# A change to a kernel

A Trainium2 kernel in Tile. Each change is traced through the code before it is run; then its result is given, and at the end why.

## The inputs

From the reference program:

~~~python
D_MODEL = 1024
BATCH = 1
SEQ = 256
DEPTH = 2
HEAD_DIM = 64
HEADS_PER_GROUP = D_MODEL // (2 * HEAD_DIM)
ATTN_GROUPS = ((128, 1), (512, 4), (2048, 16))
N_GROUPS = len(ATTN_GROUPS)
N_ATTN_HEADS = N_GROUPS * HEADS_PER_GROUP
GROUP_WIDTH = HEADS_PER_GROUP * HEAD_DIM
ATTN_OUT = GROUP_WIDTH
BLOCK = 128
REL_BUCKETS = 32
REL_MAX_DIST = 2048
NEG = -1e30
SSM_WIDTH = D_MODEL // 2
SSM_GROUP = 16
SSM_GROUPS = SSM_WIDTH // SSM_GROUP
SSM_STATE = 64
DT_MIN = 1e-3
DT_MAX = 1e-1
D_FF = 2816
QKV_COLS = 3 * N_GROUPS * GROUP_WIDTH
IN_COLS = QKV_COLS + SSM_WIDTH + 2 * D_MODEL
N_MOD = 9
EPS = 1e-6
kernel_name = "hybrid_dilated_attn_s5_macaron_adaln"
_drawn_inputs = setup_inputs
def setup_inputs(seed: int = 0) -> dict:
    key = jax.random.key(seed)
    ks = jax.random.split(key, 26)
    f32 = jnp.float32
    def nrm(k, shape, scale):
        return jax.random.normal(k, shape, f32) * scale
    G, P = SSM_GROUPS, SSM_STATE
    return {
        'x': nrm(ks[0], (BATCH, SEQ, D_MODEL), 1.0),
        'c': nrm(ks[1], (BATCH, D_MODEL), 1.0),
        'w_ada': nrm(ks[2], (DEPTH, D_MODEL, N_MOD * D_MODEL), 0.5 * D_MODEL ** -0.5),
        'b_ada': nrm(ks[3], (DEPTH, N_MOD * D_MODEL), 0.02),
        'norm_ffn1': 1.0 + nrm(ks[4], (DEPTH, D_MODEL), 0.05),
        'w_ffn1_in': nrm(ks[5], (DEPTH, D_MODEL, 2 * D_FF), D_MODEL ** -0.5),
        'w_ffn1_out': nrm(ks[6], (DEPTH, D_FF, D_MODEL), D_FF ** -0.5),
        'norm_mix': 1.0 + nrm(ks[7], (DEPTH, D_MODEL), 0.05),
        'w_in': nrm(ks[8], (DEPTH, D_MODEL, IN_COLS), D_MODEL ** -0.5),
        'rel_bias': nrm(ks[9], (REL_BUCKETS, N_ATTN_HEADS), 0.5),
        'lam_re': -0.5 + nrm(ks[10], (DEPTH, G, P), 0.01),
        'lam_im': jnp.tile(math.pi * jnp.arange(P, dtype=f32), (DEPTH, G, 1)),
        'log_dt': jax.random.uniform(ks[11], (DEPTH, G), f32, math.log(DT_MIN), math.log(DT_MAX)),
        'b_re': nrm(ks[12], (DEPTH, G, P, SSM_GROUP), (2 * SSM_GROUP) ** -0.5),
        'b_im': nrm(ks[13], (DEPTH, G, P, SSM_GROUP), (2 * SSM_GROUP) ** -0.5),
        'c_re': nrm(ks[14], (DEPTH, G, SSM_GROUP, P), SSM_STATE ** -0.5),
        'c_im': nrm(ks[15], (DEPTH, G, SSM_GROUP, P), SSM_STATE ** -0.5),
        'd_skip': nrm(ks[16], (DEPTH, G, SSM_GROUP), 1.0),
        'w_glu': nrm(ks[17], (DEPTH, SSM_WIDTH, 2 * D_MODEL), SSM_WIDTH ** -0.5),
        'w_attn_proj': nrm(ks[18], (DEPTH, ATTN_OUT, D_MODEL), ATTN_OUT ** -0.5),
        'w_out': nrm(ks[19], (DEPTH, D_MODEL, D_MODEL), D_MODEL ** -0.5),
        'norm_ffn2': 1.0 + nrm(ks[20], (DEPTH, D_MODEL), 0.05),
        'w_ffn2_in': nrm(ks[21], (DEPTH, D_MODEL, 2 * D_FF), D_MODEL ** -0.5),
        'w_ffn2_out': nrm(ks[22], (DEPTH, D_FF, D_MODEL), D_FF ** -0.5),
        'final_norm': 1.0 + nrm(ks[23], (D_MODEL,), 0.05),
    }
def setup_inputs(seed=0):
    import zlib
    import numpy as np
    out = dict(_drawn_inputs(seed))
    spreads = {}
    factors = {'b_ada': 2.945,
     'norm_ffn1': 5.343,
     'norm_mix': 7.953,
     'rel_bias': 2.725,
     'lam_re': 64.0,
     'lam_im': 56.288,
     'log_dt': 64.0,
     'b_re': 64.0,
     'b_im': 64.0,
     'c_re': 64.0,
     'c_im': 64.0,
     'norm_ffn2': 5.115}
    for name, (base, spread) in spreads.items():
        noise = np.random.default_rng([zlib.crc32(name.encode()), seed]).standard_normal(out[name].shape)
        drawn = base * np.exp(spread * noise) if base else spread * noise
        out[name] = __import__('jax').numpy.asarray(drawn.astype(out[name].dtype))
    for name, factor in factors.items():
        out[name] = (out[name] * factor).astype(out[name].dtype)
    return out
~~~

## The kernel

This version passes the check below. Parts that the changes do not touch are left out, as marked.

~~~python
import math
from contextlib import ExitStack
import numpy as np
import concourse.bass as bass
import concourse.tile as tile
from concourse import mybir
from concourse._compat import with_exitstack
F32 = mybir.dt.float32
F32R = mybir.dt.float32r
I32 = mybir.dt.int32
AF = mybir.ActivationFunctionType
ALU = mybir.AluOpType
E = mybir.EngineType
PSUM = bass.MemoryType.PSUM
DRAM = bass.MemoryType.DRAM
D = 1024
S = 256
L = 2
DFF = 2816
NH = 8
NG = 3
KC = D // 128
FC = DFF // 128
EPS = 1e-6
NEG = -1e30
GROUPS = ((128, 1), (512, 4), (2048, 16))
BLOCKS = ((0, -1), (0, 0), (1, 0), (2, 0), (0, 1))
NB = len(BLOCKS)
RAW = 4
NHB = 7
M0 = 6
X0 = 12, 19, 31, 37
def spread(nw, na):
    o = []
    for i in range(nw):
        o.append("w")
        o += ["a"] * ((i + 1) * na // nw - i * na // nw)
    return o
ADA_IN = (12, None, 12, 12, None, 4)
ADA_OUT = (2, None, 1, 6, None, 0)
ADA_MIX = (None, 10, None, None, 5, None)
BOOT = 8
GPS = 0
MIX0, MIXN = 16, 18
EARLY = 4
SOON = 100
J0 = 2, 0
J2 = 3, 1
NZ = 6
NATIVE = ()
UNITS = 33, 38, 33
def plan_units():
# ... lines 53 to 71 left out
    return order, n["w"], n["a"]
def ada_chunks(gi):
    o = [(0, 0), (0, 1)] if gi == 0 else [((gi - 1) // 3, 3 * ((gi - 1) % 3) + 2)]
    if 0 < gi < 3 * L:
        o += [(gi // 3, 3 * (gi % 3)), (gi // 3, 3 * (gi % 3) + 1)]
    return o
def permutation():
    i = np.arange(S)
    return 2 * (i % 128) + i // 128
@with_exitstack
def trunk(ctx, tc, xT, cv, par, ssmp, cst, emat, tbl, wada, wpk, bmat, cmat, out):
    nc = tc.nc
    V, A, G, T, SY = nc.vector, nc.scalar, nc.gpsimd, nc.tensor, nc.sync
    order, NW, NA = plan_units()
    base = ctx.enter_context(tc.tile_pool(name="base", bufs=1))
    ring = ctx.enter_context(tc.tile_pool(name="ring", bufs=1))
    pp = ctx.enter_context(tc.tile_pool(name="pp", bufs=8, space=PSUM))
    dr = ctx.enter_context(tc.tile_pool(name="dr", bufs=1, space=DRAM))
    tmp = ctx.enter_context(tc.tile_pool(name="tmp", bufs=2))
    def bank(name):
        return pp.tile([128, 512], F32, tag="ps", name=name)
# ... lines 93 to 101 left out
    def pump(lim=len(order)):
        while state["dma"] < lim and state["dma"] < state["low"] + RAW:
            kind, i = order[state["dma"]]
            t = ring.tile([128, 2048], F32, tag="raw", bufs=RAW, name="raw")
            SY.dma_start(out=t, in_=(wpk if kind == "w" else wada)[i])
            raw[(kind, i)] = t
            state["dma"] += 1
    def finish(u):
        state["done"].add(pos[u])
        while state["low"] in state["done"]:
            state["low"] += 1
        pump()
    def take_ada():
        while state["ada"] >= 8 and state["low"] < len(order) and order[state["low"]][0] == "a":
            ada_unit()
    def split_one(low=None):
# ... lines 118 to 128 left out
        if 3 <= i < BOOT:
            hi, lo = (boot.tile([128, 8, 128], F32R, name=f"w{n}{i}") for n in ("hi", "lo"))
        else:
            hi = ring.tile([128, 8, 128], F32R, tag="hi", bufs=NHB, name="whi")
            lo = ring.tile([128, 8, 128], F32R, tag="lo", bufs=NHB, name="wlo")
        A.copy(out=hi.rearrange("p a b -> p (a b)"), in_=src)
# ... lines 135 to 141 left out
    def look():
        lim = min(state["half"] + NHB, len(parts))
        while state["split"] < lim and ("w", parts[state["split"]] // 2) in raw:
            split_one()
    def half(ahead=True):
        i = state["half"]
        if ahead:
            look()
        assert i in halves, (i, state["split"], state["dma"], state["low"], order[state["low"]])
        state["half"] += 1
        return halves.pop(i)
    def several(n):
        i = state["half"]
        state["half"] += n
        return [halves.pop(i + j) for j in range(n)]
    cur = [None, 0]
    def wtile():
        if cur[0] is None or cur[1] == 8:
            cur[0], cur[1] = half(), 0
        k = cur[1]
        cur[1] += 1
        return cur[0][0][:, k, :], cur[0][1][:, k, :]
    def mm3(ps, wh, wl, x, start, stop):
        T.matmul(ps, lhsT=wh, rhs=x[:, 0], start=start, stop=False)
        T.matmul(ps, lhsT=wh, rhs=x[:, 1], start=False, stop=False)
        T.matmul(ps, lhsT=wl, rhs=x[:, 1], start=False, stop=stop)
    def mm2(ps, wh, wl, x, start, stop):
        T.matmul(ps, lhsT=wh, rhs=x.rearrange("p a b -> p (a b)"), start=start, stop=False)
        T.matmul(ps[:, :S], lhsT=wl, rhs=x[:, 1], start=False, stop=stop)
    def mmt(ps, x, t, wh, wl, start, stop):
        sl = slice(128 * t, 128 * t + 128)
        T.matmul(ps, lhsT=x[:, 0, sl], rhs=wh, start=start, stop=False)
        T.matmul(ps, lhsT=x[:, 1, sl], rhs=wh, start=False, stop=False)
        T.matmul(ps, lhsT=x[:, 1, sl], rhs=wl, start=False, stop=stop)
    def block512(name, x, n, tock):
        ps = [bank(name) for t in range(2)]
        for h in range(n // 2):
            wh, wl = (w.rearrange("p (a b) c -> p a (b c)", a=2) for w in half())
            for t in range(2):
                for k in (2 * h, 2 * h + 1):
                    mmt(ps[t], x[k], t, wh[:, k % 2], wl[:, k % 2], k == 0, k == n - 1)
            tock()
        return ps
    def mmz(ps, wh, wl, z, start, stop):
        T.matmul(ps, lhsT=wh, rhs=z[:, 1], start=start, stop=False)
        T.matmul(ps, lhsT=wh, rhs=z[:, 0], start=False, stop=False)
        T.matmul(ps, lhsT=wl, rhs=z[:, 0], start=False, stop=stop)
    cs = base.tile([128, 385], F32, name="cs")
    prm = base.tile([128, 208], F32, name="prm")
    cb = base.tile([128, D], F32, name="cb")
    xt = base.tile([128, KC, S], F32, name="xt")
    xs = [xt[:, k, :] for k in range(KC)]
    prep_ctx = ExitStack()
    prep = prep_ctx.enter_context(tc.tile_pool(name="prep", bufs=1))
    ssp = prep.tile([128, 96], F32, name="ssp")
    A.dma_start(out=cb[0:1], in_=cv)
# ... lines 198 to 203 left out
    ident = cs[:, 0:128]
# ... lines 205 to 209 left out
    one = prep.tile([1, 128], F32, name="one")
    V.memset(one, 1.0)
    cpi = base.tile([128, 2], F32, name="cpi")
# ... lines 213 to 216 left out
    def ada_unit():
# ... lines 218 to 220 left out
        gi = agrp["gi"]
        if agrp["c"] == 0:
            agrp["m"] = base.tile([128, 24], F32, name="mods", tag="mods", bufs=3)
# ... lines 224 to 241 left out
    def scale_of(sc, norm):
        s = base.tile([128, 8], F32, name="nscale", tag="nscale", bufs=2)
        V.scalar_tensor_tensor(out=s, in0=sc, scalar=1.0, in1=norm, op0=ALU.add, op1=ALU.mult)
        return s
    MU, AD, SU = ALU.mult, ALU.add, ALU.subtract
    def ts(o, i, s1, op0, s2=None, op1=None):
        if op1 is None:
            V.tensor_scalar(out=o, in0=i, scalar1=s1, scalar2=None, op0=op0)
        else:
            V.tensor_scalar(out=o, in0=i, scalar1=s1, scalar2=s2, op0=op0, op1=op1)
    def tt(o, a, b, op):
        V.tensor_tensor(out=o, in0=a, in1=b, op=op)
    def stt(o, a, s, b, op0, op1):
        V.scalar_tensor_tensor(out=o, in0=a, scalar=s, in1=b, op0=op0, op1=op1)
    stat = {}
    def stat_sq(k):
        t = tmp.tile([128, S], F32, name="sq", tag="sqa" if k == 0 else "sh", bufs=1 if k == 0 else 3)
        A.activation(out=t, in_=xs[k], func=AF.Square)
        stat[k] = t
        if k == 0:
            stat["acc"] = t
    def stat_add(k):
        if k > 0:
            V.tensor_tensor(out=stat["acc"], in0=stat["acc"], in1=stat.pop(k), op=ALU.add)
    def soon(fn):
        def run(*args):
            with tc.high_priority(offset=SOON):
                return fn(*args)
        return run
    @soon
    def stat_mm(*more):
        accs = [stat["acc"], *more]
        stat["ps"] = bank("stat")
        for t in range(2):
            for n, acc in enumerate(accs):
                T.matmul(stat["ps"][:, t:t + 1], lhsT=acc[:, 128 * t:128 * t + 128], rhs=ones, start=n == 0,
                         stop=n == len(accs) - 1)
    @soon
    def rstd_start():
        ms, mh = (tmp.tile([128, 2], F32, name=n, tag=n, bufs=1) for n in ("ms", "mh"))
        i0 = tmp.tile([128, 2], I32, name="ri", tag="ri", bufs=1)
# ... lines 283 to 286 left out
        for n in range(3):
            tn = [tmp.tile([128, 1], F32, name="rt", tag="rt", bufs=4) for c in range(2)]
            yn = [tmp.tile([128, 1], F32, name="rn", tag="rn", bufs=4) for c in range(2)]
# ... lines 290 to 296 left out
    def rstd_spread(ys):
        ps = bank("rstd")
        for t in range(2):
            T.matmul(ps[:, 128 * t:128 * t + 128], lhsT=ys[t].to_broadcast([128, 128]), rhs=ident,
                     start=True, stop=True)
        return ps[:, :S]
    def split_act(src, hi, lo):
        A.copy(out=hi, in_=src)
        V.tensor_sub(out=lo, in0=src, in1=hi)
    def part_tile(k):
        return base.tile([128, 2, S], F32R, name=f"hx{k}", tag=f"hx{k}")
    def h_tiles(r, scale, shift, hx):
        def first(k):
            t = tmp.tile([128, S], F32, name="hn", tag="sh", bufs=3)
            if k % 2:
                stt(t, xs[k], scale[:, k:k + 1], r, MU, MU)
            else:
                tt(t, xs[k], r, MU)
            return t
        t = first(0)
        for k in range(KC):
# ... lines 318 to 320 left out
            if k % 2:
                A.activation(out=hi, in_=t, func=AF.Identity, bias=b)
            else:
                A.activation(out=t, in_=t, func=AF.Identity, scale=scale[:, k:k + 1], bias=b)
                A.copy(out=hi, in_=t)
            n = first(k + 1) if k + 1 < KC else None
            if k % 2:
                stt(lo, t, b, hi, AD, SU)
            else:
                tt(lo, t, hi, SU)
            t = n
            yield
    @soon
    def add_to_x(k, ps, gate):
        for h in (1, 0):
            stt(xs[k], ps[:, h * S:h * S + S], gate[:, k:k + 1], xs[k], MU, AD)
    NLT = L * 16
    def small(name, n=NLT, dt=F32):
        return base.tile([128, n], dt, name=name)
    MAGIC = 12582912.0
    LN2H = float(np.float32(0.693359375))
    LN2L = math.log(2.0) - 0.693359375
    def gts(o, i, s1, op0, s2=None, op1=None):
        if op1 is None:
            G.tensor_scalar(out=o, in0=i, scalar1=s1, scalar2=None, op0=op0)
        else:
            G.tensor_scalar(out=o, in0=i, scalar1=s1, scalar2=s2, op0=op0, op1=op1)
    def gtt(o, a, b, op):
        G.tensor_tensor(out=o, in0=a, in1=b, op=op)
    def gstt(o, a, s, b, op0, op1):
        t = base.tile([128, NLT], F32, name="gst", tag="gst", bufs=2)
        gts(t, a, s, op0)
        gtt(o, t, b, op1)
    def emit_exp(o, x, pool):
        n = NLT
        k = pool.tile([128, n], F32, name="e0", tag="e0")
        r = pool.tile([128, n], F32, name="e1", tag="e1")
        p = pool.tile([128, n], F32, name="e2", tag="e2")
        ki = pool.tile([128, n], I32, name="e3", tag="e3")
        k2 = pool.tile([128, n], F32, name="e4", tag="e4")
# ... lines 361 to 381 left out
    def ssm_params(pool):
        lre, lim, ldt = ssp[:, 0:32], ssp[:, 32:64], ssp[:, 64:96]
        def tl(nm):
            return pool.tile([128, NLT], F32, name=nm, tag=nm)
# ... lines 386 to 392 left out
        V.reciprocal(out=iden, in_=den)
# ... lines 394 to 397 left out
        def trunc(v, bits):
            m, e = math.frexp(v)
            return math.ldexp(math.floor(m * 2 ** bits) / 2 ** bits, e)
# ... lines 401 to 444 left out
    wd = dr.tile([NH, NB, 256], F32, name="wd")
    tabd = [[dr.tile([128, 2, S], F32, name=f"tab{l}_{s}") for s in range(16)] for l in range(L)]
    def table_side(l, pool):
        def turns(s):
            c = 16 * l + s
            p = pool.tile([128, S], F32, name="tp", tag="tp", bufs=3)
            q = pool.tile([128, S], F32, name="tq", tag="tq", bufs=2)
            b = pool.tile([128, S], F32, name="tr", tag="tr", bufs=1)
            A.activation(out=p, in_=tvec, func=AF.Copy, scale=fhi[:, c:c + 1])
            A.activation(out=q, in_=tvec, func=AF.Copy, scale=flo[:, c:c + 1])
            gts(b, p, -0.125, AD, MAGIC, AD)
            gts(b, b, MAGIC, SU)
            gtt(p, p, b, SU)
            gtt(p, p, q, AD)
            return p
        ns = {}
        for s in range(18):
# ... lines 462 to 464 left out
            if s >= 2:
                n = ns.pop(s - 2)
                tab = pool.tile([128, 2, S], F32, name="tb", tag="tb", bufs=2)
# ... lines 468 to 472 left out
    def gate_of(sub):
        g = base.tile([128, 8], F32, name="gate", tag="gate", bufs=2)
        ts(g, mod[sub + 1][:, 0:8], 0.5, MU)
        return g
    def pre_of(sub):
        m = mod[sub]
        return scale_of(m[:, 16:24], norms[sub]), m[:, 8:16]
    def make_next(sub, pool):
        if sub == 3 * L:
            return None
        scale, shift = pre_of(sub)
        if sub in NATIVE:
            z = pool.tile([128, KC, S + 2], F32, name="z")
            A.copy(out=z[:, :, S:S + 2], in_=shift.unsqueeze(2).to_broadcast([128, KC, 2]))
            return scale, shift, z
        z = pool.tile([128, KC, 2, S + 2], F32R, name="z")
        sh2 = shift.unsqueeze(2).to_broadcast([128, KC, 2])
        A.copy(out=z[:, :, 0, S:S + 2], in_=sh2)
        tt(z[:, :, 1, S:S + 2], sh2, z[:, :, 0, S:S + 2], SU)
        return scale, shift, z
    def z_act(k, nx):
        def scaled():
            if nx:
                o = nx[2][:, k, 0, :S] if len(nx[2].shape) == 4 else nx[2][:, k, :S]
                A.activation(out=o, in_=xs[k], func=AF.Copy, scale=nx[0][:, k:k + 1])
        if k < KC - 1:
            scaled()
        stat_sq(k)
        if k == KC - 1:
            scaled()
    def z_dve(k, nx):
        stat_add(k)
        if nx and len(nx[2].shape) == 4:
            stt(nx[2][:, k, 1, :S], xs[k], nx[0][:, k:k + 1], nx[2][:, k, 0, :S], MU, SU)
    @soon
    def after_x(k, nx):
        if k > 0:
            z_act(k - 1, nx)
        if k > 1:
            z_dve(k - 2, nx)
        if k == KC - 1:
            z_act(k, nx)
            z_dve(k - 1, nx)
            if nx:
                z_dve(k, nx)
            else:
                stat_mm(stat[k])
        if not nx:
            for j in [k - 1] * (k > 0) + [k] * (k == KC - 1):
                A.activation(out=xs[j], in_=xs[j], func=AF.Copy, scale=norms[6][:, j:j + 1])
    side = []
    def tick():
        while side:
            if side[0] is None:
                side.pop(0)
                break
            try:
                next(side[0])
                break
            except StopIteration:
                side.pop(0)
    def first_block(nx, sj, rj):
        scale, shift, z = nx
        look()
        hs = several(4)
        pss = [bank("b1") for _ in range(4)]
        def mm(j, w, k):
            mmz(pss[j][:, :S + 2], w[0][:, k, :], w[1][:, k, :], z[:, k], k == 0, k == KC - 1)
        hx = []
        def steps(n, splits=0):
            for _ in range(n):
                next(ht, None)
            for _ in range(splits):
                split_one()
# ... lines 547 to 552 left out
        for j in range(4):
            for k in range(5, KC):
                mm(j, hs[j], k)
            if j == rj:
                rps = rstd_spread(ys)
                rs = tmp.tile([128, S], F32, name="rs", tag="sqa", bufs=1)
# ... lines 559 to 573 left out
    def first_sublayer():
# ... lines 575 to 578 left out
        xr = boot.tile([128, KC, S], F32, name="xr")
# ... lines 580 to 585 left out
        stat["acc"] = boot.tile([128, S], F32, name="sq")
# ... lines 587 to 590 left out
        eb = boot.tile([33, NB, 256], F32, name="eb")
        tb = boot.tile([33, 24], F32, name="tb")
# ... lines 593 to 599 left out
        ps = rstd_spread(ys)
        r = boot.tile([128, S], F32, name="r0")
        A.copy(out=r, in_=ps)
# ... lines 603 to 610 left out
        v = boot.tile([NH, NB, 256], F32, name="vsb")
# ... lines 612 to 615 left out
        b1, sc, sh = (boot.tile([128, 8], F32, name=n) for n in ("b1", "sc", "sh"))
        stt(b1, bada[0][:, 8:16], 1.0, norms[0], AD, MU)
        hs = several(BOOT)
        pss = [bank("b1") for _ in range(BOOT)]
        hx, late = [], []
        def low():
            if late:
                x, t = late.pop(0)
                tt(x[:, 0], t, x[:, 1], SU)
        def mms(k):
            for j in range(BOOT):
                T.matmul(pss[j][:, :S], lhsT=hs[j][0][:, k, :], rhs=hx[k][:, 1], start=k == 0, stop=False)
                T.matmul(pss[j][:, :S], lhsT=hs[j][1][:, k, :], rhs=hx[k][:, 1], start=False, stop=False)
            for j in range(BOOT):
                T.matmul(pss[j][:, :S], lhsT=hs[j][0][:, k, :], rhs=hx[k][:, 0], start=False, stop=k == KC - 1)
        for k in range(KC):
# ... lines 632 to 638 left out
            t = boot.tile([128, S], F32, name="hb", tag="hb", bufs=2)
# ... lines 640 to 656 left out
    def backwards(t):
        e = t[:, 127:128]
        return bass.AP(tensor=e.tensor, offset=e.offset, ap=[list(e.ap[0]), [128, 2], [-1, 128]])
    def in_time(t):
        return t.rearrange("p (m k) -> p k m", k=2)
    def first_out(ps, rs):
        t = tmp.tile([128, S], F32, name="fo", tag="sh", bufs=3)
        b = tmp.tile([128, 1], F32, name="fb", tag="fb", bufs=4)
        tt(t, ps[:, :S], rs, MU)
        V.tensor_copy(out=b, in_=ps[:, S:S + 1])
        return t, b
    boot_ctx = ExitStack()
    boot = boot_ctx.enter_context(tc.tile_pool(name="boot", bufs=1))
    def ffn_sub(sub, nx, close):
# ... lines 671 to 679 left out
        fp = fctx.enter_context(tc.tile_pool(name=f"ffn{sub}", bufs=1, reuse_waits="tile"))
        if sub in (0, 2):
            side.extend([None] * (12 if sub == 0 else 8) + [table_side(sub // 2, fp)])
        ax = []
        def flat(t):
            return t.rearrange("p a b -> p (a b)")
        def column(q, j, ahead):
            if pss:
                return pss.pop(0), rs is not None
            ps = bank("pc") if q is None else q
            wh, wl = half(ahead)
            for k in range(KC):
                mm3(ps[:, j * S:j * S + S], wh[:, k, :], wl[:, k, :], hx[k], k == 0, k == KC - 1)
            return ps[:, j * S:j * S + S], False
        for p in range(FC // 2):
            sl = fp.tile([128, 2, S], F32, name="sl", tag="sl", bufs=2)
            mu = fp.tile([128, 2, S], F32, name="mu", tag="mu", bufs=2)
            a = fp.tile([128, 2, 2, S], F32R, name=f"ax{p}")
            for g in range(2):
# ... lines 699 to 713 left out
                if whole:
                    if g == 0:
                        A.activation(out=flat(sl), in_=q, func=AF.Silu)
                    else:
                        V.tensor_mul(out=flat(mu), in0=flat(sl), in1=q)
                tick()
            tick()
            split_act(mu, a[:, :, 1], a[:, :, 0])
            ax += [a[:, 0], a[:, 1]]
        gate = gate_of(sub)
        nxt = make_next(sub + 1, fp)
        for d in range(KC):
            ps = bank("fo")
            for k in range(FC):
                wh, wl = wtile()
                mm2(ps, wh, wl, ax[k], k == 0, k == FC - 1)
                if k % 8 == 7:
                    tick()
            add_to_x(d, ps, gate)
# ... lines 733 to 736 left out
    def mix_sub(sub, l, nx, close):
        with tc.manual_schedule(engines={E.PE}):
            pss, rs, hx = first_block(nx, *(J2 if sub % 3 == 2 else J0))
        close()
        mctx = ExitStack()
        mp = mctx.enter_context(tc.tile_pool(name=f"mix{sub}", bufs=1, reuse_waits="tile"))
        if 1:
            sctx = ExitStack()
            sp = sctx.enter_context(tc.tile_pool(name=f"ssm{sub}", bufs=1, reuse_waits="tile"))
            bT = sp.tile([128, 1024], F32, name="bT", tag="pq", bufs=1)
            bh, bl = (sp.tile([128, 2, 4, 128], F32R, name=n) for n in ("bh", "bl"))
# ... lines 748 to 750 left out
            def load_tab(s):
                tabs[s] = sp.tile([128, 2, S], F32, name="tab", tag="tab", bufs=3)
                G.dma_start(out=tabs[s], in_=tabd[l][s])
            def load_bias(p):
                bts[p] = mp.tile([128, 2, 128 * NB], F32, name="bt", tag="bt", bufs=1)
                row = wd[2 * p, 0:1, :]
                G.dma_start(out=bts[p].rearrange("p a (b c) -> p (a b) c", c=128),
                            in_=bass.AP(tensor=row.tensor, offset=row.offset, ap=[[1, 128], [256, 2 * NB], [1, 128]]))
# ... lines 759 to 761 left out
            cT = sp.tile([128, 2, 16, 16], F32, name="cT", tag="xs", bufs=2)
            ct = sp.tile([128, 2, 16, 16], F32, name="ct", tag="xs", bufs=2)
            cw = sp.tile([128, 2, 16, 32], F32, name="cw")
# ... lines 765 to 768 left out
            def ctt(o, a, b, op):
                V.tensor_tensor(out=o, in0=a, in1=b, op=op)
# ... lines 771 to 782 left out
            for j in range(4):
                t, c = first_out(pss.pop(0), rs)
                ux.append(sp.tile([128, 2, S], F32R, name="ux", tag="ux", bufs=4))
# ... lines 786 to 791 left out
            def at(slot, fn, *args):
                ev.setdefault(slot, []).append((fn, args))
            def tock():
                for fn, args in ev.pop(now[0], ()):
                    fn(*args)
                now[0] += 1
            prods, yps, bus, yys = {}, {}, {}, {}
            def ssm_in(s):
                q, jj = divmod(s, 4)
                ps = bank("bu")
                r = slice(32 * jj, 32 * jj + 32)
                for i in range(2):
                    for n, (w, u) in enumerate(((bh, 0), (bh, 1), (bl, 1))):
                        T.matmul(ps[:, i * S:i * S + S], lhsT=w[r, i, q, :], rhs=ux[q][r, u], start=n == 0, stop=n == 2,
                                 tile_position=(32 * jj, 0))
                bus[s] = ps
            def ssm_turn(s):
                tab = tabs[s]
                pv = bus.pop(s).rearrange("p (i t) -> p i t", i=2)
                pq = sp.tile([128, 2, 2, S], F32, name="pq", tag="pq", bufs=1)
                p1, p2 = pq[:, 0], pq[:, 1]
                tt(pq, pv.unsqueeze(1).to_broadcast([128, 2, 2, S]),
                   tab.unsqueeze(2).to_broadcast([128, 2, 2, S]), MU)
                tt(p1[:, 0], p1[:, 0], p2[:, 1], AD)
                tt(p1[:, 1], p1[:, 1], p2[:, 0], SU)
                prods[s] = (p1, p2)
            def ssm_scan(s):
# ... lines 819 to 824 left out
                x = sp.tile([128, 2, S], F32, name="xs", tag="xs", bufs=2)
# ... lines 826 to 830 left out
            def ssm_out(s):
                q, jj = divmod(s, 4)
                if jj == 1:
                    yps[q] = bank("yps")
                for i in range(2):
                    for j2 in (jj - 1, jj):
                        T.matmul(yps[q][32 * j2:32 * j2 + 32, :S], lhsT=cw[:, i, 4 * q + j2, :],
                                 rhs=prods[4 * q + j2][:, i], start=i == 0, stop=i == 1,
                                 tile_position=(0, 32 * j2))
            def ssm_skip(q):
                yys[q] = tmp.tile([128, S], F32, name="yy", tag="sqa", bufs=1)
                d = dskip[:, 4 * l + q:4 * l + q + 1]
                stt(yys[q], ux[q][:, 1], d, yps.pop(q)[:, :S], MU, AD)
                stt(yys[q], ux[q][:, 0], d, yys[q], MU, AD)
            def ssm_gelu(q):
                g = yys[q]
                A.activation(out=g, in_=g, func=AF.Gelu_apprx_tanh)
                yx.append(sp.tile([128, 2, S], F32R, name="yx", tag="ux", bufs=4))
                A.copy(out=yx[q][:, 1].rearrange("p (k m) -> p k m", k=2), in_=in_time(g))
            def ssm_low(q):
                V.tensor_tensor(out=yx[q][:, 0].rearrange("p (k m) -> p k m", k=2), in0=in_time(yys.pop(q)),
                                in1=yx[q][:, 1].rearrange("p (k m) -> p k m", k=2), op=SU)
            ox = mp.tile([128, 4, 2, S], F32R, name="ox")
            qk, vv, po, pr, pts, dgs = {}, {}, {}, {}, {}, []
            KTS = (((0, 1), (0, 0), (1, 0), (2, 0)), ((0, 1), (1, 1), (2, 1), (0, 0)))
            def att_s(p, qt):
                t = qk[p]
                pr[p, qt] = [bank("lg") for j in range(2)]
                for n, (g, kt) in enumerate(KTS[qt]):
                    for j in range(2):
                        T.matmul(pr[p, qt][j][:, 128 * n:128 * n + 128],
                                 lhsT=t[64 * j:64 * j + 64, g, 128 * qt:128 * qt + 128],
                                 rhs=t[64 * j:64 * j + 64, 3 + g, 128 * kt:128 * kt + 128],
                                 start=True, stop=True, tile_position=(64 * j, 0))
            def att_max(p, qt, j):
                bt = bts[p]
                lg = mp.tile([128, 512], F32, name="lg", tag="lg", bufs=4)
                st = mp.tile([128, 4], F32, name="st", tag="st", bufs=4)
                V.tensor_tensor_reduce(out=lg, in0=pr[p, qt][j], in1=bt[:, j, 128 * qt:128 * qt + 512], scale=1.0,
                                       scalar=-3.0e38, op0=AD, op1=ALU.max, accum_out=st[:, 0:1])
                ts(st[:, 1:2], st[:, 0:1], -1.0, MU)
                pr[p, qt][j] = (lg, st)
                if qt == 1 and p < 3 and j == 1:
                    load_bias(p + 1)
            def att_exp(p, qt):
                for lg, st in pr[p, qt]:
                    A.activation(out=lg, in_=lg, func=AF.Exp, bias=st[:, 1:2], accum_out=st[:, 2:3])
            def att_norm(p, qt):
                for lg, st in pr[p, qt]:
                    V.reciprocal(out=st[:, 3:4], in_=st[:, 2:3])
                    A.activation(out=lg, in_=lg, func=AF.Copy, scale=st[:, 3:4])
            def att_t(p, qt):
                pts[p, qt] = []
                for lg, st in pr.pop((p, qt)):
                    pt = bank("pt")
                    for n in range(4):
                        T.transpose(pt[:, 128 * n:128 * n + 128], lg[:, 128 * n:128 * n + 128], ident)
                    pts[p, qt].append(pt)
            def att_ev(p, qt):
                o = []
                for pt in pts[p, qt]:
                    ptb = mp.tile([128, 512], F32, name="ptb", tag="ptb", bufs=2)
                    A.copy(out=ptb, in_=pt)
                    o.append(ptb)
                pts[p, qt] = o
            def att_v(p, qt):
                vt = vv[p // 2]
                if qt == 0:
                    po[p] = bank("po")
                pb = pts.pop((p, qt))
                for n, (g, kt) in enumerate(KTS[qt]):
                    for j in range(2):
                        h = 2 * p + j
                        T.matmul(po[p][64 * j:64 * j + 64, 128 * qt:128 * qt + 128],
                                 lhsT=vt[:, g, kt, 64 * (h % 4):64 * (h % 4) + 64],
                                 rhs=pb[j][:, 128 * n:128 * n + 128], start=n == 0, stop=n == 3,
                                 tile_position=(0, 64 * j))
            def att_out(p):
                split_act(backwards(po.pop(p)), ox[:, p, 1].rearrange("p (k m) -> p k m", k=2),
                          ox[:, p, 0].rearrange("p (k m) -> p k m", k=2))
            for p, x0 in enumerate(X0):
                for qt in range(2):
                    x = x0 + 3 * qt
                    at(x, att_s, p, qt)
                    at(x + 1, att_max, p, qt, 0)
                    at(x + 2, att_max, p, qt, 1)
                    for n, fn in enumerate((att_exp, att_norm, att_t, att_ev, att_v)):
                        at(x + 3 + n, fn, p, qt)
                at(x + 8, att_out, p)
# ... lines 920 to 932 left out
            def v_quad(b):
                t = mp.tile([128, 3, 2, 256], F32, name="vt", tag="vt", bufs=2)
                for g in range(3):
                    ps = bank("v")
                    hs = [half(), half()]
                    for tt_ in range(2):
                        o = ps[:, 256 * tt_:256 * tt_ + 256]
                        for k in range(KC):
                            a, b2 = hs[k // 4]
                            wh = a[:, 2 * (k % 4):2 * (k % 4) + 2, :].rearrange("p a b -> p (a b)")
                            wl = b2[:, 2 * (k % 4):2 * (k % 4) + 2, :].rearrange("p a b -> p (a b)")
                            sl = slice(128 * tt_, 128 * tt_ + 128)
                            T.matmul(o, lhsT=hx[k][:, 0, sl], rhs=wh, start=k == 0, stop=False)
                            T.matmul(o, lhsT=hx[k][:, 1, sl], rhs=wh, start=False, stop=False)
                            T.matmul(o, lhsT=hx[k][:, 1, sl], rhs=wl, start=False, stop=k == KC - 1)
                        tock()
                    A.copy(out=t[:, g].rearrange("p a b -> p (a b)"), in_=ps)
                vv[b] = t
            def qk_pair(p):
                t = mp.tile([128, 6, S], F32, name="qk", tag="qk", bufs=2)
                for i in range(6):
                    if pss:
                        f, c = first_out(pss.pop(0), rs)
                        ts(t[:, i].rearrange("p (k m) -> p k m", k=2), backwards(f), c, AD, 0.125, MU)
                        tock()
                        continue
                    ps = bank("qk")
                    wh, wl = half()
                    for k in range(KC):
                        mm3(ps[:, :S], wh[:, k, :], wl[:, k, :], hx[k], k == 0, k == KC - 1)
                    if i < 3:
                        A.activation(out=t[:, i].rearrange("p (k m) -> p k m", k=2), in_=backwards(ps), func=AF.Copy,
                                     scale=0.125)
                    else:
                        A.copy(out=t[:, i], in_=ps[:, :S])
                    tock()
                qk[p] = t
            qk_pair(0)
            v_quad(0)
            qk_pair(1)
            v_quad(1)
            qk_pair(2)
            qk_pair(3)
            th = {}
            tslots = []
            for i in range(3):
                big = mp.tile([128, 3, 512], F32, name="thb", tag="qk" if i else "vt", bufs=2)
                tslots += [big[:, n] for n in range(3)]
            for dp in range(4):
                for gi in range(2):
                    ps = bank("gt")
                    for j in range(2):
                        wh, wl = half()
                        for k in range(KC):
                            mm3(ps[:, j * S:j * S + S], wh[:, k, :], wl[:, k, :], hx[k], k == 0, k == KC - 1)
                        tock()
                    t = tslots.pop(0)
                    A.activation(out=t, in_=ps, func=AF.Tanh, scale=0.5)
                    th[gi, dp] = t
            for dp in range(4):
                ps = bank("ap")
                wh, wl = half()
                for j in range(2):
                    for k in range(4):
                        mm3(ps[:, j * S:j * S + S], wh[:, 4 * j + k, :], wl[:, 4 * j + k, :], ox[:, k], k == 0, k == 3)
                stt(th[0, dp], th[0, dp], 1.0, ps, AD, MU)
                tock()
            mx = []
            for dp in range(4):
                pa, pb = bank("ga"), bank("gb")
                for q in (pb, pa):
                    wh, wl = half()
                    for j in range(2):
                        for k in range(4):
                            mm3(q[:, j * S:j * S + S], wh[:, 4 * j + k, :], wl[:, 4 * j + k, :], yx[k], k == 0, k == 3)
                    tock()
                tb = mp.tile([128, 512], F32, name="tb", tag="lg", bufs=4)
                A.activation(out=tb, in_=pb, func=AF.Tanh, scale=0.5)
                stt(tb, tb, 1.0, pa, AD, MU)
                stt(th[1, dp], th[1, dp], 1.0, tb, AD, MU)
                stt(th[0, dp], th[1, dp], 0.5, th[0, dp], MU, AD)
                for j in range(2):
                    k = 2 * dp + j
                    mx.append(part_tile(k))
                    split_act(th[0, dp][:, j * S:j * S + S], mx[k][:, 1], mx[k][:, 0])
            assert not ev
            sctx.close()
            gate = gate_of(sub)
            nxt = make_next(sub + 1, mctx.enter_context(tc.tile_pool(name=f"z{sub}", bufs=1, reuse_waits="tile")))
            look()
            hs = several(4)
            pss = [bank("mo") for _ in range(4)]
            for k in range(KC):
                for j in range(4):
                    mm2(pss[j], hs[j][0][:, k, :], hs[j][1][:, k, :], mx[k], k == 0, k == KC - 1)
            for d in range(KC):
                if d < 4:
                    ps = pss[d]
                else:
                    ps = bank("mo")
                    wh, wl = half()
                    for k in range(KC):
                        mm2(ps, wh[:, k, :], wl[:, k, :], mx[k], k == 0, k == KC - 1)
                add_to_x(d, ps, gate)
# ... lines 1037 to 1043 left out
            def close():
                done()
                prep_ctx.close()
# ... lines 1047 to 1053 left out
def tiles(w):
    k, n = w.shape
    return w.reshape(k // 128, 128, n // 128, 128).transpose(0, 2, 1, 3)
def pack_layer(l, a):
    seq = []
    def cols(t, n):
        seq.append(t[:, n])
    def ffn(w_in, w_out):
        t = tiles(w_in)
        for p in range(FC // 2):
            for half in range(2):
                for j in range(2):
                    cols(t, half * FC + 2 * p + j)
        t = tiles(w_out)
        for d in range(KC):
            cols(t, d)
    ffn(a["w_ffn1_in"][l], a["w_ffn1_out"][l])
    t = tiles(a["w_in"][l])
    for j in range(4):
        cols(t, 36 + j)
    def vq(b):
        for g in range(NG):
            n = 24 + 4 * g + 2 * b
            seq.append(t[:, n:n + 2].reshape(16, 128, 128))
    def qkp(p):
        for i in range(2):
            for g in range(NG):
                cols(t, 12 * i + 4 * g + p)
    qkp(0)
    vq(0)
    qkp(1)
    vq(1)
    qkp(2)
    qkp(3)
    for dp in range(4):
        for gi in range(2):
            for j in range(2):
                cols(t, 40 + 8 * gi + 2 * dp + j)
    t = tiles(a["w_attn_proj"][l])
    for d in range(KC):
        cols(t, d)
    t = tiles(a["w_glu"][l])
    for dp in range(4):
        for h in (1, 0):
            for j in range(2):
                cols(t, 8 * h + 2 * dp + j)
    t = tiles(a["w_out"][l])
    for d in range(KC):
        cols(t, d)
    ffn(a["w_ffn2_in"][l], a["w_ffn2_out"][l])
    return np.concatenate(seq, axis=0)
def t5_bucket(dist):
    max_exact = 16
    d = np.maximum(dist, max_exact).astype(np.float32)
    large = max_exact + (np.log(d / max_exact) / np.log(2048 / max_exact) * (32 - max_exact)).astype(np.int32)
    large = np.minimum(large, 31)
    return np.where(dist < max_exact, dist, large).astype(np.int32)
# ... lines 1111 to 1142 left out
    for gi in range(1, 3 * L + 1):
# ... lines 1144 to 1159 left out
def kernel(**inputs):
# ... lines 1161 to 1166 left out
    for name, v in lay.items():
        v = np.ascontiguousarray(v)
        arrays[name] = v
        args.append(nc.dram_tensor(name, v.shape, mybir.dt.from_np(v.dtype), kind="ExternalInput").ap())
    args.append(nc.dram_tensor("out", (128, KC, S), F32, kind="ExternalOutput").ap())
# ... lines 1172 to 1181 left out
~~~

## The check

Each version is built for the chip and then run in the instruction-level simulator with its race detector on. The run must end, and the outputs must be finite and agree with the reference within bounds. A version can fail by a data race, a semaphore race, a deadlock, NaN or inf, wrong values, a read of memory that it has not written, or a refusal by the build. The simulator fills memory that was never written with NaN and refuses most reads of bytes that still belong to an earlier tile. Tile gives a tile its slot at its first write; tiles of one tag take their slots in the order in which the code first writes them, while other ready work may be reordered; a deadlock over slots is found when the kernel is built.

## Change 1, to the kernel above

~~~diff
--- before.py
+++ after.py
@@ -29,7 +29,7 @@
 RAW = 4
 NHB = 7
 M0 = 6
-X0 = 12, 19, 31, 37
+X0 = 12, 24, 31, 37
 def spread(nw, na):
     o = []
     for i in range(nw):
@@ -332,8 +332,7 @@
             yield
     @soon
     def add_to_x(k, ps, gate):
-        for h in (1, 0):
-            stt(xs[k], ps[:, h * S:h * S + S], gate[:, k:k + 1], xs[k], MU, AD)
+        V.scalar_tensor_tensor(out=xs[k], in0=ps, scalar=gate[:, k:k + 1], in1=xs[k], op0=ALU.mult, op1=ALU.add)
     NLT = L * 16
     def small(name, n=NLT, dt=F32):
         return base.tile([128, n], dt, name=name)
@@ -726,10 +725,10 @@
             ps = bank("fo")
             for k in range(FC):
                 wh, wl = wtile()
-                mm2(ps, wh, wl, ax[k], k == 0, k == FC - 1)
+                mm3(ps[:, :S], wh, wl, ax[k], k == 0, k == FC - 1)
                 if k % 8 == 7:
                     tick()
-            add_to_x(d, ps, gate)
+            add_to_x(d, ps[:, :S], gate)
             after_x(d, nxt)
         while side:
             tick()
@@ -851,7 +850,7 @@
                 V.tensor_tensor(out=yx[q][:, 0].rearrange("p (k m) -> p k m", k=2), in0=in_time(yys.pop(q)),
                                 in1=yx[q][:, 1].rearrange("p (k m) -> p k m", k=2), op=SU)
             ox = mp.tile([128, 4, 2, S], F32R, name="ox")
-            qk, vv, po, pr, pts, dgs = {}, {}, {}, {}, {}, []
+            qk, po, pr, pts = {}, {}, {}, {}
             KTS = (((0, 1), (0, 0), (1, 0), (2, 0)), ((0, 1), (1, 1), (2, 1), (0, 0)))
             def att_s(p, qt):
                 t = qk[p]
@@ -894,7 +893,6 @@
                     o.append(ptb)
                 pts[p, qt] = o
             def att_v(p, qt):
-                vt = vv[p // 2]
                 if qt == 0:
                     po[p] = bank("po")
                 pb = pts.pop((p, qt))
@@ -902,7 +900,7 @@
                     for j in range(2):
                         h = 2 * p + j
                         T.matmul(po[p][64 * j:64 * j + 64, 128 * qt:128 * qt + 128],
-                                 lhsT=vt[:, g, kt, 64 * (h % 4):64 * (h % 4) + 64],
+                                 lhsT=vt[:, g, kt, 64 * h:64 * h + 64],
                                  rhs=pb[j][:, 128 * n:128 * n + 128], start=n == 0, stop=n == 3,
                                  tile_position=(0, 64 * j))
             def att_out(p):
@@ -930,24 +928,11 @@
                     at(m + 4, ssm_skip, s // 4)
                     at(m + 5, ssm_gelu, s // 4)
                     at(m + 6, ssm_low, s // 4)
-            def v_quad(b):
-                t = mp.tile([128, 3, 2, 256], F32, name="vt", tag="vt", bufs=2)
+            def v_all():
                 for g in range(3):
-                    ps = bank("v")
-                    hs = [half(), half()]
-                    for tt_ in range(2):
-                        o = ps[:, 256 * tt_:256 * tt_ + 256]
-                        for k in range(KC):
-                            a, b2 = hs[k // 4]
-                            wh = a[:, 2 * (k % 4):2 * (k % 4) + 2, :].rearrange("p a b -> p (a b)")
-                            wl = b2[:, 2 * (k % 4):2 * (k % 4) + 2, :].rearrange("p a b -> p (a b)")
-                            sl = slice(128 * tt_, 128 * tt_ + 128)
-                            T.matmul(o, lhsT=hx[k][:, 0, sl], rhs=wh, start=k == 0, stop=False)
-                            T.matmul(o, lhsT=hx[k][:, 1, sl], rhs=wh, start=False, stop=False)
-                            T.matmul(o, lhsT=hx[k][:, 1, sl], rhs=wl, start=False, stop=k == KC - 1)
-                        tock()
-                    A.copy(out=t[:, g].rearrange("p a b -> p (a b)"), in_=ps)
-                vv[b] = t
+                    ps = block512("v", hx, KC, tock)
+                    for t in range(2):
+                        A.copy(out=vt[:, g, t], in_=ps[t])
             def qk_pair(p):
                 t = mp.tile([128, 6, S], F32, name="qk", tag="qk", bufs=2)
                 for i in range(6):
@@ -967,54 +952,44 @@
                         A.copy(out=t[:, i], in_=ps[:, :S])
                     tock()
                 qk[p] = t
+            vt = mp.tile([128, 3, 2, 512], F32, name="vt", tag="vt")
             qk_pair(0)
-            v_quad(0)
+            v_all()
             qk_pair(1)
-            v_quad(1)
             qk_pair(2)
             qk_pair(3)
             th = {}
             tslots = []
-            for i in range(3):
-                big = mp.tile([128, 3, 512], F32, name="thb", tag="qk" if i else "vt", bufs=2)
+            for i in range(4):
+                big = mp.tile([128, 3, 512], F32, name="thb", tag="qk" if i > 1 else f"th{i}", bufs=2 if i > 1 else 1)
                 tslots += [big[:, n] for n in range(3)]
-            for dp in range(4):
+            for db in range(2):
                 for gi in range(2):
-                    ps = bank("gt")
+                    for t, ps in enumerate(block512("gt", hx, KC, tock)):
+                        th[gi, db, t] = tslots.pop(0)
+                        A.activation(out=th[gi, db, t], in_=ps, func=AF.Tanh, scale=0.5)
+            for db in range(2):
+                for t, ps in enumerate(block512("ap", [ox[:, k] for k in range(4)], 4, tock)):
+                    stt(th[0, db, t], th[0, db, t], 1.0, ps, AD, MU)
+            mx = []
+            for db in range(2):
+                pb = block512("gb", yx, 4, tock)
+                pa = block512("ga", yx, 4, tock)
+                for t in range(2):
+                    tb = mp.tile([128, 512], F32, name="tb", tag="lg", bufs=4)
+                    A.activation(out=tb, in_=pb[t], func=AF.Tanh, scale=0.5)
+                    stt(tb, tb, 1.0, pa[t], AD, MU)
+                    stt(th[1, db, t], th[1, db, t], 1.0, tb, AD, MU)
+                    stt(th[0, db, t], th[1, db, t], 0.5, th[0, db, t], MU, AD)
+                for n in range(2):
+                    pt = bank("mt")
                     for j in range(2):
-                        wh, wl = half()
-                        for k in range(KC):
-                            mm3(ps[:, j * S:j * S + S], wh[:, k, :], wl[:, k, :], hx[k], k == 0, k == KC - 1)
-                        tock()
-                    t = tslots.pop(0)
-                    A.activation(out=t, in_=ps, func=AF.Tanh, scale=0.5)
-                    th[gi, dp] = t
-            for dp in range(4):
-                ps = bank("ap")
-                wh, wl = half()
-                for j in range(2):
-                    for k in range(4):
-                        mm3(ps[:, j * S:j * S + S], wh[:, 4 * j + k, :], wl[:, 4 * j + k, :], ox[:, k], k == 0, k == 3)
-                stt(th[0, dp], th[0, dp], 1.0, ps, AD, MU)
-                tock()
-            mx = []
-            for dp in range(4):
-                pa, pb = bank("ga"), bank("gb")
-                for q in (pb, pa):
-                    wh, wl = half()
+                        for t in range(2):
+                            T.transpose(pt[:, S * j + 128 * t:S * j + 128 * t + 128],
+                                        th[0, db, t][:, 256 * n + 128 * j:256 * n + 128 * j + 128], ident)
                     for j in range(2):
-                        for k in range(4):
-                            mm3(q[:, j * S:j * S + S], wh[:, 4 * j + k, :], wl[:, 4 * j + k, :], yx[k], k == 0, k == 3)
-                    tock()
-                tb = mp.tile([128, 512], F32, name="tb", tag="lg", bufs=4)
-                A.activation(out=tb, in_=pb, func=AF.Tanh, scale=0.5)
-                stt(tb, tb, 1.0, pa, AD, MU)
-                stt(th[1, dp], th[1, dp], 1.0, tb, AD, MU)
-                stt(th[0, dp], th[1, dp], 0.5, th[0, dp], MU, AD)
-                for j in range(2):
-                    k = 2 * dp + j
-                    mx.append(part_tile(k))
-                    split_act(th[0, dp][:, j * S:j * S + S], mx[k][:, 1], mx[k][:, 0])
+                        mx.append(part_tile(4 * db + 2 * n + j))
+                        split_act(pt[:, S * j:S * j + S], mx[-1][:, 1], mx[-1][:, 0])
             assert not ev
             sctx.close()
             gate = gate_of(sub)
@@ -1024,7 +999,7 @@
             pss = [bank("mo") for _ in range(4)]
             for k in range(KC):
                 for j in range(4):
-                    mm2(pss[j], hs[j][0][:, k, :], hs[j][1][:, k, :], mx[k], k == 0, k == KC - 1)
+                    mm3(pss[j][:, :S], hs[j][0][:, k, :], hs[j][1][:, k, :], mx[k], k == 0, k == KC - 1)
             for d in range(KC):
                 if d < 4:
                     ps = pss[d]
@@ -1032,8 +1007,8 @@
                     ps = bank("mo")
                     wh, wl = half()
                     for k in range(KC):
-                        mm2(ps, wh[:, k, :], wl[:, k, :], mx[k], k == 0, k == KC - 1)
-                add_to_x(d, ps, gate)
+                        mm3(ps[:, :S], wh[:, k, :], wl[:, k, :], mx[k], k == 0, k == KC - 1)
+                add_to_x(d, ps[:, :S], gate)
                 after_x(d, nxt)
         return nxt, mctx.close
     nx, close = None, boot_ctx.close
@@ -1071,32 +1046,28 @@
     t = tiles(a["w_in"][l])
     for j in range(4):
         cols(t, 36 + j)
-    def vq(b):
-        for g in range(NG):
-            n = 24 + 4 * g + 2 * b
-            seq.append(t[:, n:n + 2].reshape(16, 128, 128))
+    def wide(t, n):
+        seq.append(t[:, n:n + 4].reshape(-1, 128, 128))
     def qkp(p):
         for i in range(2):
             for g in range(NG):
                 cols(t, 12 * i + 4 * g + p)
     qkp(0)
-    vq(0)
+    for g in range(NG):
+        wide(t, 24 + 4 * g)
     qkp(1)
-    vq(1)
     qkp(2)
     qkp(3)
-    for dp in range(4):
+    for db in range(2):
         for gi in range(2):
-            for j in range(2):
-                cols(t, 40 + 8 * gi + 2 * dp + j)
+            wide(t, 40 + 8 * gi + 4 * db)
     t = tiles(a["w_attn_proj"][l])
-    for d in range(KC):
-        cols(t, d)
+    for db in range(2):
+        wide(t, 4 * db)
     t = tiles(a["w_glu"][l])
-    for dp in range(4):
+    for db in range(2):
         for h in (1, 0):
-            for j in range(2):
-                cols(t, 8 * h + 2 * dp + j)
+            wide(t, 8 * h + 4 * db)
     t = tiles(a["w_out"][l])
     for d in range(KC):
         cols(t, d)
~~~

### Trace

1. The hunks, in order.
   - `X0`: second head pair starts at slot 24 instead of 19.
   - `add_to_x`: one Vector operation on a [128,256] PSUM view instead of two.
   - FFN output: `mm2` on 512 columns becomes `mm3` on `ps[:, :S]`.
   - Dicts: `vv` and `dgs` go, and `att_v` reads a single `vt[:, g, kt, 64*h...]`.
   - `v_quad` becomes `v_all` through `block512`. `vt` is [128,3,2,512], one buffer.
   - `thb`: four tiles, with tags `th0`, `th1`, `qk`, `qk`.
   - Gates, attention projection and GLU use `block512`, giving token-major results, then four transposes per `mt` bank.
   - Output projection uses `mm3`.
   - `pack_layer`: `wide` packs four column tiles per k.

2. Does the slot clock still reach every event? Old: 6+6+6+6+6+6 = 36, then 16, 4, 8, giving 64. New: `qk_pair(0)` 6; `v_all` 3 blocks of `n // 2` = 4, so 12; three pairs 18, giving 36. Gates are 4 blocks of 4 = 16, projection 2 blocks of 2 = 4, GLU 4 blocks of 2 = 8. The total is again 64, so `assert not ev` sees the same end.

3. Are the weight halves consumed one for one? V: 12 before, 3*4 = 12 now. Gates 16 and 16; projection 4 and 4; GLU 8 and 8. `wide` on `t[:, n:n+4]` gives k-major tiles. Half h holds k = 2h and 2h+1, each four columns wide, and `"p (a b) c -> p a (b c)"` with a=2 gives [128,2,512], indexed `wh[:, k % 2]`. First trip k=0 and 1, last k=6 and 7, `stop` at k=7. For 4-deep weights there are two halves, k=0,1 and 2,3. The order matches the packing: `db` outer, `gi` inner; GLU packs h=1 first and the code fills `pb` first.

4. Attention timing. `qk[0]` is set after slot 5 and `att_s(0,0)` is at 12. V units are slots 6 to 17, with the last copy into `vt` before slot 18; the first `att_v` is 12+7 = 19. `qk_pair(1)` takes 18 to 23, and `att_s(1,0)` is at 24, after `qk[p] = t`. Pair 2 takes 24 to 29, used at 31. Pair 3 takes 30 to 35, used at 37. The last `att_out` is 37+11 = 48, before the projection at 52. The old 19 would have met a missing `qk[1]`; 24 removes that.

5. Ring reuse. `qk[3]` takes the slot of `qk[1]` in unit 30; the last reader is `att_s(1,1)` at 27. `bts[2]` is loaded at slot 29 after the last read of `bts[1]` and is used at 32. `lg`: (1,1) takes two tiles at 28 and 29 and is last read by `att_t` at 32; (2,0) takes two at 32 and 33. At most four are live. `big` 2 is first written after slot 51, long after `att_s(2,1)` at 34. Only eight of twelve `tslots` are written, so `big` 3 is never used or read.

6. PSUM banks, eight in all. At slot 32: `po` 1, `pr(2,0)` 2, `pt(1,1)` 2, making 5; the `qk` bank has already had its last reader issued. At slot 39: block 2, `po` 1, `pt(2,1)` 2, one remaining `pr(3,0)`, making 6. The scan events add `bu` and `yps`; with one of each the count is 8. Their slots are in lines partly left out. GLU holds `pb` 2 and `pa` 2, then `mt`. The printed lines show no ninth live bank.

7. Values. `mmt` computes lo·hi, hi·hi and hi·lo, the same three products. The output partition is the token and the column is the feature, so head h sits at `64*h`. In the transpose, `th[0, db, t][:, 256n+128j...]` goes to `pt[:, S*j+128t...]`, so chunk `4*db+2*n+j` has its tokens in order, t=0 then t=1. `mx` is appended in that order, 0 to 7. The transposes do not accumulate, so the clearing of `has_written` bits that the Trainium skill's PSUM page describes leaves the neighbours' data alone. `part_tile` reuses the `hx` slots after the last gate matmul at unit 51.

8. `mm3(ps[:, :S], ...)` puts all products in columns 0 to 255, and `add_to_x(d, ps[:, :S], gate)` reads exactly those. The old second half is no longer needed. `scalar_tensor_tensor` has one PSUM tensor, which is legal. `split_act(pt...)` likewise has one PSUM input in `tensor_sub`.

9. Does the mix sublayer fit in SBUF? `vt` stays at 3*2*512*4 = 12288 bytes against 2*6144 before. `th0` and `th1` add 2*6144 = 12288, because before, `thb` lived in `vt` and `qk` slots. Bytes per partition from the printed tiles:
   - ring: raw 4*8192 = 32768; hi and lo 14*4096 = 57344; total 90112.
   - base: cs 1540, prm 832, cb 4096, xt 8192, `hx` 8*2048 = 16384; total 31044.
   - tmp: sqa 1024, sh 3072; total 4096.
   - mp: bt 5120, lg 8192, ox 8192, ptb 4096, vt 12288, qk 12288, new th 12288; total 62464.
   - sp: pq 4096, bh and bl 8192, xs 4096, cw 4096, tab 6144, ux 8192; total 34816.
   
   The sum is 222532, before the small tiles (among them mods 288, gst 256, gate, nscale, rt, rn, st and the 128-byte `small` tiles).

10. Are all those live together? `mctx` closes only after the sublayer, and `sp` closes at `sctx.close()`, after the gates, so `th0`, `th1` and all of `sp` coexist. The Trainium skill's SBUF page gives about 208 KiB usable, 224 less 16 of descriptor scratch. The new sum exceeds it by more than 9,500 bytes before the small tiles.

11. Cross-check with the passing code: 222532 − 12288 = 210244, plus roughly 1300 for small printed tiles and some 128-byte parameters, which lands just below about 208 KiB. So the count agrees with a kernel that fits under that limit with very little free. The setting of the scratch size, if any, would be in `kernel`, which is partly left out. With a smaller scratch the new sum still lies under the 229376 physical bytes.

12. Weighing: slots, packing, order, rings, banks and algebra close. The one fault found is 12288 added bytes in a sublayer that already fills the usable partition, which the builder would meet at allocation, before any run. The remaining doubt is the unseen scratch size. The forecast is a refusal for space.

Verdict before the run: the build refuses it (chance of passing: 40 in 100).

### Result

The version was refused by the build.

~~~text
ValueError: Not enough space for pool "ssm1" with 34 kb per partition, max_allocated=0 in MemoryType.SB. There was 22.46875 kb per partition left
  Pool allocated at kernel.py:744
  line 1145, in kernel: trunk(tc, *args)
~~~

## Trying a fix

Steps 9 and 10 found it: "34 kb" for `ssm1` is step 9's 34816-byte `sp` sum, 11.53125 above the "22.46875 kb" left. Tags `th0` and `th1` add 12 kb. Reusing dead `qk` and `vt` slots, in order of availability, supplies it.

~~~diff
--- before.py
+++ after.py
@@ -961,6 +961,6 @@
             th = {}
             tslots = []
-            for i in range(4):
-                big = mp.tile([128, 3, 512], F32, name="thb", tag="qk" if i > 1 else f"th{i}", bufs=2 if i > 1 else 1)
+            for i in range(3):
+                big = mp.tile([128, 3, 512], F32, name="thb", tag="qk" if i < 2 else "vt", bufs=2 if i < 2 else 1)
                 tslots += [big[:, n] for n in range(3)]
             for db in range(2):
~~~

The patch returns 12 kb, leaving 34.46875 for 34. Nine `tslots` cover eight results. Indices 0 to 2 follow `att_s(2,1)` at slot 34; 3 to 5 start after slot 43, past `att_s(3,1)` at 40; 6 and 7 follow slot 51, past the last `att_v` at 47. Slot reuse therefore waits only on earlier code. The remaining risk is PSUM pressure from SSM events in left-out lines, which the refusal hid; it looks smaller than the gain. Chance of passing: 85 in 100.

The patched version passed the check.

The pass confirms that `ssm1` fits once `thb` reuses dead slots, and that the `qk` and `vt` reuse, with the rest of change 1, holds in the simulator; the patched version was not run on a chip. The patch cures the fault. It gives up only the separate `th0` and `th1` slots, so the first six gate results wait for `qk` readers and the last two for `vt` readers.

## Why change 1 failed

A pool must fit in the bytes that are left while the pools opened before it are still open. The rule comes from the message and from the nesting of `sctx` inside `mctx`. Before the change, all three `thb` tiles took slots under the tags `vt` and `qk`, which the pool already held, so the gate results added no bytes and `ssm1` fitted with 480 bytes to spare.

On a chip. The build refuses this version, so no program exists and nothing reaches a chip.

The trace in hindsight. Steps 9 and 10 decided it and hold. On their limit of about 208 KiB, the space that the message leaves puts about 2,100 bytes in tiles outside step 9's sum. Step 11's conclusion, very little free, holds. The runs fix the shortage; they do not separate the scratch size from the unprinted tiles. The failing version was refused before any run, so no simulation tested steps 2 to 8 on it. The pass of the patched version bears out their slots, packing and algebra where the code is unchanged; step 5's account of `big` 2 and `big` 3 describes the failing layout and no longer applies.

To carry over. When a change gives scratch tiles new tags instead of slots already held by dead tiles, add the new slots in bytes to every pool open at the same time, including a nested pool opened later. Here 12 KiB met a margin of 480 bytes.
